# A change to a kernel

A Trainium2 kernel in Tile. Each change is traced through the code before it is run; then its result is given, and at the end why.

## The inputs

From the reference program:

~~~python
D_MODEL = 2048
BATCH = 1
SEQ = 256
DEPTH = 1
MIX_WIDTH = D_MODEL
ATTN_WIDTH = MIX_WIDTH // 2
CONV_WIDTH = MIX_WIDTH - ATTN_WIDTH
DIFF_HEAD_DIM = 64
DIFF_V_DIM = 2 * DIFF_HEAD_DIM
N_DIFF_HEADS = ATTN_WIDTH // DIFF_V_DIM
IN_COLS = 3 * ATTN_WIDTH + 2 * CONV_WIDTH
CONV_KERNEL = 31
D_FF = 5632
ROPE_THETA = 10000.0
Q_BLOCK = 128
RMS_EPS = 1e-6
LN_EPS = 1e-5
FFN_RESIDUAL_WEIGHT = 0.5
N_MOD = 9
POS_OFFSET_MAX = 1024
kernel_name = 'hybrid_diffattn_conformer_macaron_block'
_drawn_inputs = setup_inputs
def setup_inputs(seed: int = 0) -> dict:
    key = jax.random.key(seed)
    ks = jax.random.split(key, 32)
    f32 = jnp.float32
    D, F, L = D_MODEL, D_FF, DEPTH
    def nrm(k, shape, s):
        return jax.random.normal(k, shape, f32) * s
    gate_offset = jnp.repeat(jnp.tile(jnp.array([0.0, 0.0, 1.0], f32), 3), D)
    positions = (jnp.arange(SEQ, dtype=jnp.int32)[None, :]
                 + jax.random.randint(ks[2], (BATCH, 1), 0, POS_OFFSET_MAX, dtype=jnp.int32))
    return {
        'x': nrm(ks[0], (BATCH, SEQ, D), 1.0),
        'c': nrm(ks[1], (BATCH, D), 1.0),
        'positions': positions,
        'w_ada': nrm(ks[3], (L, D, N_MOD * D), 0.1 * D ** -0.5),
        'b_ada': nrm(ks[4], (L, N_MOD * D), 0.02) + gate_offset,
        'ffn1_norm': 1.0 + nrm(ks[5], (L, D), 0.02),
        'ffn1_w_gu': nrm(ks[6], (L, D, 2 * F), D ** -0.5),
        'ffn1_w_down': nrm(ks[7], (L, F, D), F ** -0.5),
        'mix_norm': 1.0 + nrm(ks[8], (L, D), 0.02),
        'w_in': nrm(ks[9], (L, D, IN_COLS), D ** -0.5),
        'q_norm': 1.0 + nrm(ks[10], (L, DIFF_HEAD_DIM), 0.02),
        'k_norm': 1.0 + nrm(ks[11], (L, DIFF_HEAD_DIM), 0.02),
        'lambda_q1': nrm(ks[12], (L, DIFF_HEAD_DIM), 0.1),
        'lambda_k1': nrm(ks[13], (L, DIFF_HEAD_DIM), 0.1),
        'lambda_q2': nrm(ks[14], (L, DIFF_HEAD_DIM), 0.1),
        'lambda_k2': nrm(ks[15], (L, DIFF_HEAD_DIM), 0.1),
        'subln': 1.0 + nrm(ks[16], (L, DIFF_V_DIM), 0.02),
        'conv_w': nrm(ks[17], (L, CONV_KERNEL, CONV_WIDTH), CONV_KERNEL ** -0.5),
        'conv_b': nrm(ks[18], (L, CONV_WIDTH), 0.02),
        'conv_ln_g': 1.0 + nrm(ks[19], (L, CONV_WIDTH), 0.02),
        'conv_ln_b': nrm(ks[20], (L, CONV_WIDTH), 0.02),
        'w_out': nrm(ks[21], (L, MIX_WIDTH, D), MIX_WIDTH ** -0.5),
        'ffn2_norm': 1.0 + nrm(ks[22], (L, D), 0.02),
        'ffn2_w_gu': nrm(ks[23], (L, D, 2 * F), D ** -0.5),
        'ffn2_w_down': nrm(ks[24], (L, F, D), F ** -0.5),
    }
def setup_inputs(seed=0):
    import zlib
    import numpy as np
    out = dict(_drawn_inputs(seed))
    spreads = {}
    factors = {'ffn1_norm': 5.569,
     'mix_norm': 3.45,
     'q_norm': 6.116,
     'k_norm': 6.576,
     'lambda_q2': 200.0,
     'subln': 155.055,
     'conv_b': 14.206,
     'conv_ln_g': 179.092,
     'conv_ln_b': 186.564,
     'ffn2_norm': 29.802,
     'lambda_q1': 3.284}
    for name, (base, spread) in spreads.items():
        noise = np.random.default_rng([zlib.crc32(name.encode()), seed]).standard_normal(out[name].shape)
        drawn = base * np.exp(spread * noise) if base else spread * noise
        out[name] = __import__('jax').numpy.asarray(drawn.astype(out[name].dtype))
    for name, factor in factors.items():
        out[name] = (out[name] * factor).astype(out[name].dtype)
    return out
~~~

## The kernel

This version passes the check below. Parts that the changes do not touch are left out, as marked.

~~~python
from collections import deque
from contextlib import ExitStack, nullcontext
import numpy as np
import concourse.bass as bass
import concourse.tile as tile
from concourse import mybir
from concourse._compat import with_exitstack
F32 = mybir.dt.float32
F32R = mybir.dt.float32r
BF16 = mybir.dt.bfloat16
I32 = mybir.dt.int32
AF = mybir.ActivationFunctionType
ALU = mybir.AluOpType
AX = mybir.AxisListType
P = 128
D = 2048
S = 256
NT = 2
KT = 16
F = 5632
NCH = 22
NFT = 44
H = 8
DH = 64
CK = 31
UNITS = 3
PRE = 3
DVE_COLS = 2
SOONER = 150
AHEAD = 3
EXT = (1,) * 8 + (2,) * 4 + (3,) * 3
LOADS = [(0,), (1,), (2, 3), (4, 5), (6, 7)] + [(c,) for c in range(8, NCH)]
BY_TILE = 5
X_BEHIND = 2
AGAIN = [4, 5, 6]
EARLY = [[3, 8, 9], [4, 5, 6], [7, 10, 11], [12, 13, 14]]
EARLY_3 = [13, 14]
DUE = ((8, 4), (16, 6), (22, 8), (57, 16), (108, 24), (151, 32))
TAPS = (6, 5, 6, 6, 6, 6, 8, 6, 6, 6)
TAPS_OUT = 12
WIDE = tuple(range(CK - 9, CK - 1))
RMS_EPS = 1e-6
LN_EPS = 1e-5
LAM_INIT = 0.8 - 0.6 * float(np.exp(-0.3 * 0))
NEG = -1e30
_COLS = {}
def _cols():
    pos = 0
    for name, n in (("c", KT), ("bada", 144), ("ident", P), ("n1", 16), ("nm", 16), ("n2", 16), ("convw", 8 * CK),
                    ("convb", 8), ("lng", 8), ("lnb", 8), ("subln", 1), ("qn", DH), ("kn", DH), ("lam", 4 * DH),
                    ("inv", 32), ("mask", P)):
        _COLS[name] = (pos, n)
        pos += n
    return pos
NCOLS = _cols()
@with_exitstack
def block_kernel(ctx: ExitStack, tc: tile.TileContext, x_in, pos_in, w_ada, small, w_gu1, w_dn1,
                 w_in, w_out, w_gu2, w_dn2, out):
    nc = tc.nc
    const = ctx.enter_context(tc.tile_pool(name="const", bufs=1))
    blkp = ctx.enter_context(tc.tile_pool(name="blkp", bufs=28))
    rawp = ctx.enter_context(tc.tile_pool(name="rawp", bufs=4))
    whp = ctx.enter_context(tc.tile_pool(name="whp", bufs=4))
    wlp = ctx.enter_context(tc.tile_pool(name="wlp", bufs=4))
    tmpp = ctx.enter_context(tc.tile_pool(name="tmpp", bufs=6))
    smp = ctx.enter_context(tc.tile_pool(name="smp", bufs=8))
    dramp = ctx.enter_context(tc.tile_pool(name="dramp", bufs=1, space=bass.MemoryType.DRAM))
    accp = ctx.enter_context(tc.tile_pool(name="accp", bufs=6, space=bass.MemoryType.PSUM))
    tpp = ctx.enter_context(tc.tile_pool(name="tpp", bufs=2, space=bass.MemoryType.PSUM))
    uid = [0]
    def nm(s):
        uid[0] += 1
        return f"{s}_{uid[0]}"
    def blk(shape, dtype=F32):
        return blkp.tile(shape, dtype, tag="blk", name=nm("blk"))
    def tmp(shape, dtype=F32):
        return tmpp.tile(shape, dtype, tag="tmp", name=nm("tmp"))
    def sm(shape, tag="sm"):
        return smp.tile(shape, F32, tag=tag, name=nm(tag))
    def acc_tile(shape=(P, 512)):
        return accp.tile(list(shape), F32, tag="acc", name=nm("acc"))
    def tp_tile(shape=(P, 512)):
        return tpp.tile(list(shape), F32, tag="tp", name=nm("tp"))
    cst = const.tile([P, NCOLS], F32, name="cst")
    pos_i = const.tile([P, NT], I32, name="pos_i")
    xall = const.tile([P, NT, D], F32, name="xall")
    x = [xall[:, :, n * 512:(n + 1) * 512] for n in range(4)]
    first_cols = _COLS["nm"][0]
    nc.sync.dma_start(out=cst[:, :first_cols], in_=small[:, :first_cols])
    def load_x(t):
        return nc.sync.dma_start(out=xall[:, t, :], in_=x_in[t * P:(t + 1) * P, :])
    load_x(0)
    def col(name):
        p0, n = _COLS[name]
        return cst[:, p0:p0 + n]
    ident = col("ident")
    c_col = const.tile([P, KT], F32, name="c_col")
    identb = const.tile([P, P], BF16, name="identb")
    maskb = const.tile([P, P], BF16, name="maskb")
    half = const.tile([P, 8], F32, name="half")
    nc.gpsimd.memset(half, -0.5)
    nc.scalar.activation(out=c_col, in_=col("c"), func=AF.Silu)
    c_bc = const.tile([P, D], F32, name="c_bc")
    for i in range(4):
# ... lines 105 to 108 left out
        nc.scalar.copy(out=c_bc[:, i * 512:(i + 1) * 512], in_=pc)
    def rstd_of(ss, n, count, eps):
        nc.vector.tensor_scalar(out=ss, in0=ss, scalar1=1.0 / count, scalar2=eps, op0=ALU.mult, op1=ALU.add)
        nc.gpsimd.tensor_tensor(out=ss, in0=ss, in1=half[:, :n], op=ALU.pow)
    bg = deque()
    def fill(n):
        while n > 0 and bg:
            units, fn = bg.popleft()
            fn()
            n -= units
    def drain():
        fill(1000)
    later = []
    def after_tiles(n, fn):
        later.append([n, fn])
    def tick():
        for e in later:
            e[0] -= 1
        while later and later[0][0] <= 0:
            later.pop(0)[1]()
    def flush():
        while later:
            later.pop(0)[1]()
    ada_cols = {}
    def ada(j):
        g = j // 8
        if g not in ada_cols:
            ada_cols[g] = const.tile([P, 8], F32, name=f"ada{g}")
        raw = rawp.tile([P, D], F32, tag="raw", name=nm("raw"))
        nc.sync.dma_start(out=raw, in_=w_ada[j])
        nc.vector.tensor_tensor_reduce(out=raw, in0=raw, in1=c_bc, scale=1.0, scalar=0.0, op0=ALU.mult,
                                       op1=ALU.add, accum_out=ada_cols[g][:, j % 8:j % 8 + 1])
        if j % 2 == 1:
            p0, o = _COLS["bada"][0] + j - 1, j % 8 - 1
            nc.vector.tensor_add(out=ada_cols[g][:, o:o + 2], in0=ada_cols[g][:, o:o + 2], in1=cst[:, p0:p0 + 2])
    ada_next = [2]
    credit = [0.0]
    def ada_until(j):
        while ada_next[0] < j:
            ada(ada_next[0])
            ada_next[0] += 1
    def ada_due(rows):
        r0, j0 = DUE[0]
        for r, j in DUE[1:]:
            if rows <= r:
                ada_until(j0 + int((j - j0) * (rows - r0) / (r - r0)))
                return
            r0, j0 = r, j
        ada_until(j0)
    def ada_share(r, limit):
        credit[0] += r
        while credit[0] >= 1.0:
            credit[0] -= 1.0
            if ada_next[0] < limit:
                ada(ada_next[0])
                ada_next[0] += 1
    mods = {}
    scales = const.tile([P, 3 * KT], F32, name="scales")
    def modulation(base, k, norm):
        if (base, k) not in mods:
            j = base + 2 * k
            ada_until(j + 2)
            a = ada_cols[j // 8]
            G = scales[:, base // 3 + k:base // 3 + k + 1]
            nc.vector.scalar_tensor_tensor(out=G, in0=a[:, j % 8:j % 8 + 1], scalar=1.0, in1=col(norm)[:, k:k + 1],
                                           op0=ALU.add, op1=ALU.mult)
            mods[base, k] = (G, a[:, j % 8 + 1:j % 8 + 2])
        return mods[base, k]
    def first_modulation():
        ada_cols[0] = const.tile([P, 8], F32, name="ada0")
# ... lines 179 to 194 left out
    def gate(base, scale):
        ada_until(base + 16)
        g = sm([P, KT], "gate")
        for i in range(2):
            nc.vector.tensor_scalar(out=g[:, 8 * i:8 * i + 8], in0=ada_cols[base // 8 + i], scalar1=scale,
                                    scalar2=None, op0=ALU.mult)
        res = []
        def rest():
            tp = tp_tile()
            nc.tensor.transpose(tp[:KT, :P], g, ident)
            row = tmp([KT, P])
            nc.scalar.copy(out=row, in_=tp[:KT, :P])
            line = dramp.tile([KT, P], F32, name=nm("gate_line"))
            nc.sync.dma_start(out=line, in_=row)
            for pr in range(2):
                b = blk([P, 2, 512])
                src = line[8 * pr:8 * pr + 8, :].rearrange("k p -> (k p)").partition_broadcast(P)
                nc.sync.dma_start(out=b.rearrange("p a b -> p (a b)"), in_=src)
                res.extend((b[:, 0, :], b[:, 1, :]))
        after_tiles(1, rest)
        return res
    w_dma = [None]
    def w_tile(src, held=False, ks=(0, 4), small_raw=False):
        k0, n = ks[0], ks[1] - ks[0]
        src = src.rearrange("p (k n) -> p k n", k=4)
        if not small_raw:
            raw = rawp.tile([P, 4, 512], F32, tag="raw", name=nm("raw"))
            w_dma[0] = nc.sync.dma_start(out=raw[:, :n, :], in_=src[:, k0:k0 + n, :])
        views = {}
        for h in range(0, n, 2):
            m = min(2, n - h)
            if small_raw:
                part = blk([P, 2, 512])
                w_dma[0] = nc.sync.dma_start(out=part[:, :m, :], in_=src[:, k0 + h:k0 + h + m, :])
                rw = part[:, :m, :]
            else:
                rw = raw[:, h:h + m, :]
            hi = blk([P, 2, 512], F32R) if held else whp.tile([P, 2, 512], F32R, tag="whi", name=nm("whi"))
            nc.scalar.copy(out=hi[:, :m, :], in_=rw)
            lo = blk([P, 2, 512], F32R) if held else wlp.tile([P, 2, 512], F32R, tag="wlo", name=nm("wlo"))
            nc.vector.tensor_sub(out=lo[:, :m, :], in0=rw, in1=hi[:, :m, :].bitcast(F32))
            for j in range(m):
                views[k0 + h + j] = (hi[:, j, :], lo[:, j, :])
        return lambda j: views[j]
    def w_first(cs, held):
        n = len(cs)
        raw = blk([P, 2, 512])
        w_dma[0] = nc.sync.dma_start(out=raw[:, :n, :], in_=w_gu1[cs[0]:cs[0] + n, 0].rearrange("c p n -> p c n")[:, :, :512])
        hi = blk([P, 2, 512], F32R) if held else whp.tile([P, 2, 512], F32R, tag="whi", name=nm("whi"))
        lo = blk([P, 2, 512], F32R) if held else wlp.tile([P, 2, 512], F32R, tag="wlo", name=nm("wlo"))
        def split():
            nc.scalar.copy(out=hi[:, :n, :], in_=raw[:, :n, :])
            nc.vector.tensor_sub(out=lo[:, :n, :], in0=raw[:, :n, :], in1=hi[:, :n, :].bitcast(F32))
        return [lambda j, i=i: (hi[:, i, :], lo[:, i, :]) for i in range(n)], split
    def mm3(acc, a, w, start, stop, lo_last=False):
        ah, al = a
        wh, wl = w
        nc.tensor.matmul(acc, ah, wh, start=start, stop=False)
        if lo_last:
            nc.tensor.matmul(acc, al, wh, start=False, stop=False)
            return nc.tensor.matmul(acc, ah, wl, start=False, stop=stop)
        nc.tensor.matmul(acc, ah, wl, start=False, stop=False)
        return nc.tensor.matmul(acc, al, wh, start=False, stop=stop)
    last_mm = [None]
    def behind(t):
        return tc.issue_after(last_mm[0].ins) if t else nullcontext()
    def mm_tile(accs, w, act, k0, start, stop, ts=(0, 1), ks=(0, 4)):
        for j in range(*ks):
            for t in ts:
                last_mm[0] = mm3(accs[t], act(k0 + j, t), w(j), start and j == ks[0], stop and j == ks[1] - 1)
        tick()
    def split_from_psum(tp, hi, lo):
        nc.scalar.copy(out=hi, in_=tp)
        nc.vector.tensor_sub(out=lo, in0=tp, in1=hi.bitcast(F32))
    def square_sum(n, t, dst, vec=False):
        q = tmp([P, 512])
        if vec:
            nc.vector.tensor_tensor_reduce(out=q, in0=x[n][:, t, :], in1=x[n][:, t, :], scale=1.0, scalar=0.0,
                                           op0=ALU.mult, op1=ALU.add, accum_out=dst[:, t, n:n + 1])
            return
        nc.scalar.activation(out=q, in_=x[n][:, t, :], func=AF.Square, accum_out=dst[:, t, n:n + 1])
    class Norm:
        def __init__(self, base, norm, ss_, dve_cols=2):
            self.base, self.norm, self.ss, self.dve_cols = base, norm, ss_, dve_cols
            self.r = [None] * NT
            self.hh, self.hl = [None] * 4, [None] * 4
            self.done = set()
            self.open = {}
        def rstd(self, t):
            r = sm([P, 1], "rstd")
            nc.vector.tensor_reduce(out=r, in_=self.ss[:, t, :], axis=AX.X, op=ALU.add)
            rstd_of(r, 1, D, RMS_EPS)
            self.r[t] = r
        def begin(self, kb, t, vec):
            if self.r[t] is None:
                self.rstd(t)
            if self.hh[kb] is None:
                self.hh[kb], self.hl[kb] = blk([P, 4, S], F32R), blk([P, 4, S], F32R)
            xn = tmp([P, 512])
            if vec:
                nc.vector.tensor_scalar(out=xn, in0=x[kb][:, t, :], scalar1=self.r[t], scalar2=None, op0=ALU.mult)
            else:
                nc.scalar.activation(out=xn, in_=x[kb][:, t, :], func=AF.Identity, scale=self.r[t])
            return xn
        def transposed(self, xn):
            tp = tp_tile((P, 4, P))
            for j in range(4):
                nc.tensor.transpose(tp[:, j, :], xn[:, j * P:(j + 1) * P], ident)
            return tp, tmp([P, 4, P])
        def tile(self, src, hf, dst):
            k, ts = dst
            G, SH = modulation(self.base, k, self.norm)
            hi = self.hh[k // 4][:, k % 4, ts]
            nc.scalar.activation(out=hi, in_=src, func=AF.Identity, scale=G, bias=SH)
            nc.vector.tensor_scalar(out=hf, in0=src, scalar1=G, scalar2=SH, op0=ALU.mult, op1=ALU.add)
            self.last = nc.vector.tensor_sub(out=self.hl[k // 4][:, k % 4, ts], in0=hf, in1=hi.bitcast(F32))
        def begin_first(self):
            self.hh[0], self.hl[0] = blk([P, 4, S], F32R), blk([P, 4, S], F32R)
            tps = [tp_tile((P, 2, S)) for _ in range(2)]
            self.raws = [tps[j // 2][:, j % 2, :] for j in range(4)]
        def begin_sums(self, t):
            self.done.add((0, t))
            for n in range(4):
                square_sum(n, t, self.ss, n % 2 == 1)
            self.rstd(t)
        def begin_norm(self, t):
            self.xn = tmp([P, 512])
            nc.scalar.activation(out=self.xn, in_=x[0][:, t, :], func=AF.Identity, scale=self.r[t])
        def begin_transposes(self, t):
            for j in range(4):
                nc.tensor.transpose(self.raws[j][:, t * P:(t + 1) * P], self.xn[:, j * P:(j + 1) * P], ident)
        def piece(self, kb, t, fine=False):
            if (kb, t) in self.done:
                return
            self.done.add((kb, t))
            xn = self.begin(kb, t, fine)
            if fine:
                tp, hf = self.transposed(xn)
                for j in range(4):
                    self.tile(tp[:, j, :], hf[:, j, :], (4 * kb + j, slice(t * P, (t + 1) * P)))
                return
            self.open[kb, t] = xn
            after_tiles(1, lambda: self.complete(kb, t))
        def complete(self, kb, t):
            if (kb, t) not in self.open:
                return
            tp, hf = self.transposed(self.open.pop((kb, t)))
            hi = self.hh[kb][:, :, t * P:(t + 1) * P]
            lo = self.hl[kb][:, :, t * P:(t + 1) * P]
            for j in range(4):
                G, SH = modulation(self.base, 4 * kb + j, self.norm)
                if j < self.dve_cols:
                    nc.vector.tensor_scalar(out=hf[:, j, :], in0=tp[:, j, :], scalar1=G, scalar2=SH, op0=ALU.mult,
                                            op1=ALU.add)
                else:
                    nc.scalar.activation(out=hf[:, j, :], in_=tp[:, j, :], func=AF.Identity, scale=G, bias=SH)
            nc.scalar.copy(out=hi, in_=hf)
            nc.vector.tensor_sub(out=lo, in0=hf, in1=hi.bitcast(F32))
        def act(self, k, t):
            self.complete(k // 4, t)
            sl_ = (slice(None), k % 4, slice(t * P, (t + 1) * P))
            return self.hh[k // 4][sl_], self.hl[k // 4][sl_]
    HOLD = 3
    HOLD_DN = 3
    def ffn(st, w_gu, w_dn, gate_base, ada_a, ada_b, nxt, again, early, early_3):
        base = st.base
        act = st.act
        rows = [0]
        def ada_a_share(n):
            rows[0] += n
            if base == 0:
                ada_due(rows[0])
            else:
                ada_share(ada_a[0] * n / 4, ada_a[1])
        parts = [None] * NCH
        last_part = [None]
        def stage_a(c, w, accs, ts, n=4):
            mm_tile(accs, w, act, 0, True, True, ts, (0, n))
            if parts[c] is None:
                parts[c] = blk([P, NT, 512])
            for t in ts:
                last_part[0] = nc.scalar.copy(out=parts[c][:, t, :], in_=accs[t])
        def pieces(after=None):
            for kb in range(1, 4 if after and not any(e < 4 for e in ext) else 3):
                if ada_next[0] >= base + 8 * kb + 8:
                    with tc.issue_after(after.ins) if after else nullcontext():
                        for t in range(NT):
                            st.piece(kb, t)
        ext = [4] * NCH
        if not st.done:
            begun = [0]
            ws = {}
            def load(i):
                cs = LOADS[i]
                if ext[cs[0]] == 1:
                    views, split = w_first(cs, X_BEHIND < i < BY_TILE)
                    ws.update(zip(cs, views))
                    if i < BY_TILE:
                        return split
                    split()
                else:
                    ws[cs[0]] = w_tile(w_gu[cs[0], 0], False, (0, ext[cs[0]]), ext[cs[0]] < 4)
            def begin_ready():
                while begun[0] < 4 and base + 2 * begun[0] + 2 <= ada_next[0]:
                    st.tile(st.raws[begun[0]], tmp([P, S]), (begun[0], slice(0, S)))
                    begun[0] += 1
            for c in range(NCH):
                ext[c] = EXT[c] if c < len(EXT) else 4
            st.begin_first()
            st.begin_sums(0)
# ... lines 405 to 407 left out
            begun[0] = 1
            split = []
            for i in range(BY_TILE):
                split.append(load(i))
                if i == X_BEHIND:
                    with tc.issue_after(w_dma[0].ins):
                        w_dma[0] = load_x(1)
                rows[0] += len(LOADS[i])
            last_load = w_dma[0]
            def first(t):
                st.tile(st.raws[0][:, t * P:(t + 1) * P], tmp([P, P]), (0, slice(t * P, (t + 1) * P)))
            def products(i, t):
                for c in LOADS[i]:
                    acc = acc_tile()
                    mm3(acc, act(0, t), ws[c](0), True, True, i > 0 and t == 0)
                    if parts[c] is None:
                        parts[c] = blk([P, NT, 512])
                    last_part[0] = nc.scalar.copy(out=parts[c][:, t, :], in_=acc)
# ... lines 426 to 464 left out
        else:
# ... lines 466 to 471 left out
            for c in range(3, NCH):
# ... lines 473 to 475 left out
                pieces()
        def segments(c, first, last):
            left = [(0, (ext[c], 4))] if first == 0 and ext[c] < 4 else []
            return left + [(pc, (0, 4)) for pc in range(max(first, 1), last)]
        def add_part(c, accs):
            for t in range(NT):
                nc.vector.tensor_add(out=parts[c][:, t, :], in0=accs[t], in1=parts[c][:, t, :])
# ... lines 483 to 492 left out
        for i_g, g in enumerate(early):
# ... lines 494 to 498 left out
            for c in g:
                accs[c] = [acc_tile() for _ in range(NT)]
                begun_[c] = ext[c] < 4
                if ext[c] < 4:
                    w = w_tile(w_gu[c, 0], False, (ext[c], 4))
                    mm_tile(accs[c], w, act, 0, True, False, (0, 1), (ext[c], 4))
                    ada_a_share(4 - ext[c])
                    ext[c] = 4
                    pieces(last_part[0])
            for c in g:
                upto = 3 if c in early_3 else 2
                for pc in range(1, upto):
                    ada_until(base + 8 * pc + 8)
                    pieces(last_part[0])
                    w = w_tile(w_gu[c, pc])
                    mm_tile(accs[c], w, act, 4 * pc, pc == 1 and not begun_[c], pc == upto - 1)
                    ada_a_share(4)
                add_part(c, accs[c])
                start_of[c] = upto
        aT = [None] * NCH
        def finish(c, accs):
            p = parts[c]
            for t in range(NT):
                nc.vector.tensor_add(out=p[:, t, :], in0=accs[t], in1=p[:, t, :])
                nc.scalar.activation(out=p[:, t, :256], in_=p[:, t, :256], func=AF.Silu)
                nc.vector.tensor_mul(out=p[:, t, 256:], in0=p[:, t, :256], in1=p[:, t, 256:])
            def rest():
                tp = tp_tile((P, 2, S))
                for t in range(NT):
                    for i in range(2):
                        nc.tensor.transpose(tp[:, i, t * P:(t + 1) * P], p[:, t, 256 + i * P:256 + (i + 1) * P],
                                            ident)
                a = blk([P, 2, 2, S], F32R)
                split_from_psum(tp, a[:, 0], a[:, 1])
                aT[c] = a
            after_tiles(1, rest)
        groups = [[0, 1, 2]] + [[c] for c in range(3, NCH)]
        pend = []
        for g in groups:
            accs = {c: [acc_tile() for _ in range(NT)] for c in g}
            for i, (pc, ks) in enumerate(segments(g[0], start_of[g[0]], 4)):
                ada_until(base + 8 * pc + 8)
                pieces(last_part[0])
                for c in g:
                    w = w_tile(w_gu[c, pc], False, ks)
                    mm_tile(accs[c], w, act, 4 * pc, i == 0, pc == 3, (0, 1), ks)
                    ext[c] = 4
                    if len(g) > 1:
                        ada_a_share(ks[1] - ks[0])
                        pieces(last_part[0])
                    else:
                        ada_share(ada_b[0], ada_b[1])
                    if i == 0:
                        while pend:
                            finish(*pend.pop(0))
            for c in g:
                pend.append((c, accs[c]))
        def a_act(k, t):
            a = aT[k // 2]
            return a[:, 0, k % 2, t * P:(t + 1) * P], a[:, 1, k % 2, t * P:(t + 1) * P]
        gbc = None
        def evac_last(n, acc, t):
            for h in range(2):
                cs = slice(256 * h, 256 * h + 256)
                m = tmp([P, 256])
                nc.vector.tensor_mul(out=m, in0=acc[:, cs], in1=gbc[n][:, cs])
                nc.vector.tensor_add(out=x[n][:, t, cs], in0=x[n][:, t, cs], in1=m)
                nc.sync.dma_start(out=out[t * P:(t + 1) * P, n * 512 + 256 * h:n * 512 + 256 * h + 256],
                                  in_=x[n][:, t, cs])
        def evac(n, accs, ts=(0, 1)):
            for t in ts:
                if nxt is None and n == 3 and t == 1:
                    evac_last(n, accs[t], t)
                    continue
                m = tmp([P, 512])
                nc.vector.tensor_mul(out=m, in0=accs[t], in1=gbc[n])
                nc.vector.tensor_add(out=x[n][:, t, :], in0=x[n][:, t, :], in1=m)
                if nxt is None:
                    nc.sync.dma_start(out=out[t * P:(t + 1) * P, n * 512:(n + 1) * 512], in_=x[n][:, t, :])
                else:
                    square_sum(n, t, nxt.ss)
        prev = None
        for n in range(4):
            accs = [acc_tile() for _ in range(NT)]
            held = []
            for pc in range(11):
                hold = n == 3 and pc >= 11 - HOLD_DN
                w = w_tile(w_dn[n, pc], hold and pc > 11 - HOLD_DN)
                ada_share(ada_b[0], ada_b[1])
                if hold:
                    held.append((pc, w))
                    continue
                mm_tile(accs, w, a_act, 4 * pc, pc == 0, pc == 10)
                if pc == 0:
                    while pend:
                        finish(*pend.pop(0))
                    if prev is not None:
                        evac(*prev)
                        prev = None
                if n == 0 and pc == 6 and nxt is norm_m:
                    attention_constants()
                if n == 0 and pc == 2:
                    gbc = gate(gate_base, 0.5)
            if held:
                if nxt is not None:
                    ada_until(nxt.base + 32)
                for t in range(NT):
                    with behind(t):
                        for pc, w in held:
                            mm_tile(accs, w, a_act, 4 * pc, pc == 0, pc == 10, (t,))
                    evac(n, accs, (t,))
                    if nxt is not None:
                        nxt.piece(0, t, True)
            prev = (n, accs)
    gcs = {}
    nlam = const.tile([P, 1], F32, name="nlam")
    sl = const.tile([P, 1], F32, name="sl")
    lsum = const.tile([P, 2], F32, name="lsum")
    def attention_constants():
        nc.vector.tensor_copy(out=identb, in_=ident)
        nc.vector.tensor_copy(out=maskb, in_=col("mask"))
        pos_f = const.tile([P, NT], F32, name="pos_f")
        nc.vector.tensor_copy(out=pos_f, in_=pos_i)
        ang = const.tile([P, NT, 32], F32, name="ang")
        for t in range(NT):
            nc.vector.tensor_scalar(out=ang[:, t, :], in0=col("inv"), scalar1=pos_f[:, t:t + 1], scalar2=None,
                                    op0=ALU.mult)
        trig = tmp([P, 2, NT, 32])
        two_pi = 2.0 * np.pi
        pieces, rest = [], two_pi
        for bits in (5, 13, 21):
            v = float(np.floor(rest * 2.0 ** bits) / 2.0 ** bits)
            pieces.append(v)
            rest -= v
        pieces.append(float(np.float32(rest)))
        magic = 1.5 * 2.0 ** 23
        for i, (quarter, shift) in enumerate(((0.25, np.pi / 2), (0.0, 0.0))):
# ... lines 636 to 648 left out
        for name, sc in (("qn", 0.125), ("kn", 1.0)):
            g = col(name)
            gc = const.tile([P, NT, DH], F32, name=f"gc_{name}")
            gs = const.tile([P, NT, DH], F32, name=f"gs_{name}")
# ... lines 653 to 676 left out
    def conv_tap(cc, i, j):
        ct = 2 * cc + i
        y = ytile[ct // 4][:, ct % 4, :]
        p0 = _COLS["convw"][0] + ct * CK + j
        w = cst[:, p0:p0 + 1]
        d = CK - 1 - j
        u = uT[cc][:, i, :S - d]
        if d == 0:
            b0 = _COLS["convb"][0] + ct
            nc.scalar.activation(out=y, in_=u, func=AF.Identity, scale=w, bias=cst[:, b0:b0 + 1])
        else:
            nc.vector.scalar_tensor_tensor(out=y[:, d:], in0=u, scalar=w, in1=y[:, d:], op0=ALU.mult, op1=ALU.add)
    def conv_wide(b, j):
        d = CK - 1 - j
        pr = blk([P, 4, S])
        for i in range(4):
            p0 = _COLS["convw"][0] + (4 * b + i) * CK + j
            nc.scalar.activation(out=pr[:, i, d:], in_=uT[2 * b + i // 2][:, i % 2, :S - d], func=AF.Identity,
                                 scale=cst[:, p0:p0 + 1])
        nc.vector.tensor_add(out=ytile[b][:, :, d:], in0=pr[:, :, d:], in1=ytile[b][:, :, d:])
# ... lines 697 to 722 left out
    def qk_chunk(name, g, accs):
# ... lines 724 to 732 left out
        def transposed(t, A):
            tp = tp_tile((P, 4, P))
            Af = A.rearrange("p h d -> p (h d)")
            for i in range(4):
                nc.tensor.transpose(tp[:, i, :], Af[:, i * P:(i + 1) * P], ident)
            ts = slice(t * P, (t + 1) * P)
            if name == "q":
                nc.scalar.copy(out=dst[:, :, ts], in_=tp)
            else:
                nc.scalar.copy(out=dst[0][:DH, :, ts], in_=tp[:DH])
                nc.scalar.copy(out=dst[1][DH:, :, ts], in_=tp[DH:])
        for t in range(NT):
# ... lines 745 to 752 left out
            A = tmp([P, 8, DH])
            nc.vector.tensor_mul(out=A, in0=a3, in1=gc[:, t, :].unsqueeze(1).to_broadcast([P, 8, DH]))
            B = tmp([P, 8, DH])
# ... lines 756 to 765 left out
    def v_chunk(g, accs):
        v = blk([P, NT, 512])
        for t in range(NT):
            nc.scalar.copy(out=v[:, t, :], in_=accs[t])
        vv[g] = v
# ... lines 771 to 799 left out
        def rest():
            tp = tp_tile((P, 2, P))
            for kb in range(nk):
                nc.tensor.transpose(tp[:, kb, :], pr[:, 0, kb * P:(kb + 1) * P], ident)
            if hh_ == 0:
                aTs_of[g, qb] = blk([P, 4, 2, P])
            nc.scalar.copy(out=aTs_of[g, qb][:, hh_, :nk, :], in_=tp[:, :nk, :])
            aTs_done.add((g, qb, hh_))
# ... lines 808 to 810 left out
        while (g, qb, hh_) not in aTs_done:
# ... lines 812 to 828 left out
            def rest():
                tp2 = tp_tile((P, 4, P))
                for i in range(4):
                    nc.tensor.transpose(tp2[:, i, :], on[:, i, :], ident)
                if mh[g] is None:
                    mh[g], ml[g] = blk([P, 4, S], F32R), blk([P, 4, S], F32R)
                ts = slice(qb * P, (qb + 1) * P)
                hi = mh[g][:, :, ts]
                nc.scalar.activation(out=hi, in_=tp2, func=AF.Identity, scale=sl)
                nc.vector.scalar_tensor_tensor(out=ml[g][:, :, ts], in0=tp2, scalar=sl, in1=hi.bitcast(F32),
                                               op0=ALU.mult, op1=ALU.subtract)
                m_parts[g] += 1
            after_tiles(1 + g, rest)
    def conv_ln():
        ones = tmp([P, 1])
        nc.gpsimd.memset(ones, 1.0 / 1024.0)
        def channel_mean(src):
            s4 = blk([P, 4, S])
            nc.vector.tensor_add(out=s4, in0=src[0], in1=src[1])
# ... lines 848 to 851 left out
            def mean():
                m = tp_tile((P, NT))
                for t in range(NT):
                    nc.tensor.matmul(m[:, t:t + 1], s1[:, t * P:(t + 1) * P], ones, start=True, stop=True)
                return m
            return mean
        def spread(v):
            r = tp_tile((P, S))
            for t in range(NT):
                nc.tensor.transpose(r[:, t * P:(t + 1) * P], v[:, t:t + 1].to_broadcast([P, P]), ident)
            return r
        def sooner(stage, arg):
            with tc.high_priority(offset=SOONER):
                stage(arg)
        def stage1():
            summed = channel_mean(ytile)
            after_tiles(1, lambda: sooner(stage2, summed))
        def stage2(summed):
            mv = sm([P, NT], "rv")
            nc.vector.tensor_copy(out=mv, in_=summed())
            mean = spread(mv)
            sqs = []
            for b in range(2):
                nc.vector.tensor_sub(out=ytile[b], in0=ytile[b], in1=mean.unsqueeze(1).to_broadcast([P, 4, S]))
                q = blk([P, 4, S])
                nc.scalar.activation(out=q, in_=ytile[b], func=AF.Square)
                sqs.append(q)
            summed = channel_mean(sqs)
            after_tiles(1, lambda: sooner(stage3, summed))
        def stage3(summed):
            rv = sm([P, NT], "rv")
            nc.vector.tensor_scalar(out=rv, in0=summed(), scalar1=LN_EPS, scalar2=None, op0=ALU.add)
            nc.gpsimd.tensor_tensor(out=rv, in0=rv, in1=half[:, :NT], op=ALU.pow)
            after_tiles(1, lambda: sooner(stage4, rv))
        def stage4(rv):
            rs = spread(rv)
            for b in range(2):
                nc.vector.tensor_mul(out=ytile[b], in0=ytile[b], in1=rs.unsqueeze(1).to_broadcast([P, 4, S]))
                g0, b0 = _COLS["lng"][0] + 4 * b, _COLS["lnb"][0] + 4 * b
                for i in range(4):
                    nc.scalar.activation(out=ytile[b][:, i, :], in_=ytile[b][:, i, :], func=AF.Silu,
                                         scale=cst[:, g0 + i:g0 + i + 1], bias=cst[:, b0 + i:b0 + i + 1])
                mh[2 + b], ml[2 + b] = blk([P, 4, S], F32R), blk([P, 4, S], F32R)
                nc.scalar.copy(out=mh[2 + b], in_=ytile[b])
                nc.vector.tensor_sub(out=ml[2 + b], in0=ytile[b], in1=mh[2 + b].bitcast(F32))
                m_parts[2 + b] = NT
# ... lines 898 to 914 left out
    pend = []
    first = [(c, w_tile(w_in[c, 0], c > 0), [acc_tile() for _ in range(NT)]) for c in range(HOLD)]
    for t in range(NT):
        for c, w, accs in first:
# ... lines 919 to 923 left out
        accs = first[ci][2] if ci < HOLD else [acc_tile() for _ in range(NT)]
# ... lines 925 to 947 left out
    def attention_step(n):
        for _ in range(n):
            if probs:
                attn_probs(*probs.popleft())
            elif avq:
                attn_av(*avq.popleft())
    def m_act(k, t):
        return mh[k // 4][:, k % 4, t * P:(t + 1) * P], ml[k // 4][:, k % 4, t * P:(t + 1) * P]
    def evac_out(n, accs, ts=(0, 1)):
        for t in ts:
            m = tmp([P, 512])
            nc.vector.tensor_mul(out=m, in0=accs[t], in1=gbc[n])
            nc.vector.tensor_add(out=x[n][:, t, :], in0=x[n][:, t, :], in1=m)
            square_sum(n, t, norm2.ss)
    accs = {}
    def out_tile(n, pc, w, start, stop):
        if start:
            accs[n] = [acc_tile() for _ in range(NT)]
        mm_tile(accs[n], w, m_act, 4 * pc, start, stop)
    gbc = None
# ... lines 968 to 982 left out
    held = [(pc, w_tile(w_out[3, pc], True)) for pc in range(1, 4)]
# ... lines 984 to 986 left out
    for t in range(NT):
        with behind(t):
            for pc, w in held:
                mm_tile(accs[3], w, m_act, 4 * pc, False, pc == 3, (t,))
        evac_out(3, accs[3], (t,))
        norm2.piece(0, t, True)
    ffn(norm2, w_gu2, w_dn2, 128, (0.78, 128), (0.5, 144), None, [], [[3], [4], [5]], [])
def _f(a):
    return np.ascontiguousarray(a)
def _layout(inputs):
    g = {k: np.asarray(v) for k, v in inputs.items()}
    def cols(v, n):
        return v.reshape(n, P).T
    order = []
    for sh, sc, gt in ((0, 1, 2), (3, 4, 5), (6, 7, 8)):
        for k in range(KT):
            order += [(sc, k), (sh, k)]
        order += [(gt, k) for k in range(KT)]
    rows = [m * KT + k for m, k in order]
    w_ada = g["w_ada"][0].T.reshape(144, P, D)[rows]
    b_ada = g["b_ada"][0].reshape(144, P)[rows].T
    def rep(v):
        return np.broadcast_to(v.reshape(1, -1), (P, v.size))
    inv = (10000.0 ** (-np.arange(0, DH, 2, dtype=np.float64) / DH)).astype(np.float32)
    mask = np.where(np.arange(P)[None, :] <= np.arange(P)[:, None], 0.0, NEG).astype(np.float32)
    conv_w = g["conv_w"][0].T.reshape(8, P, CK).transpose(1, 0, 2).reshape(P, 8 * CK)
    parts = {
        "c": cols(g["c"][0], KT), "bada": b_ada, "n1": cols(g["ffn1_norm"][0], 16), "nm": cols(g["mix_norm"][0], 16),
        "n2": cols(g["ffn2_norm"][0], 16), "convw": conv_w, "convb": cols(g["conv_b"][0], 8),
        "lng": cols(g["conv_ln_g"][0], 8), "lnb": cols(g["conv_ln_b"][0], 8), "subln": cols(g["subln"][0], 1),
# ... lines 1017 to 1020 left out
    small = np.concatenate([parts[n] for n in _COLS], axis=1)
    def tiles(w, cols_list):
        k = w.shape[0]
        w4 = w.reshape(k // 512, 4, P, -1)
        res = np.empty((len(cols_list), k // 512, P, 4, 512), w.dtype)
        for i, cl in enumerate(cols_list):
            o = 0
            for a, b in cl:
                res[i, :, :, :, o:o + b - a] = w4[..., a:b].transpose(0, 2, 1, 3)
                o += b - a
        return res.reshape(len(cols_list), k // 512, P, 2048)
    gu = [[(256 * c, 256 * c + 256), (F + 256 * c, F + 256 * c + 256)] for c in range(NCH)]
    dn = [[(512 * n, 512 * n + 512)] for n in range(4)]
    wi = [[(3072 + 256 * c, 3328 + 256 * c), (4096 + 256 * c, 4352 + 256 * c)] for c in range(4)]
    for m, hg in ((0, 0), (1, 0), (0, 1), (1, 1), (2, 0), (2, 1)):
        wi.append([(1024 * m + 512 * hg, 1024 * m + 512 * hg + 512)])
    return {
        "x": _f(g["x"][0]), "positions": _f(g["positions"][0].reshape(NT, P).T),
        "w_ada": _f(w_ada), "small": _f(small),
        "w_gu1": tiles(g["ffn1_w_gu"][0], gu), "w_dn1": tiles(g["ffn1_w_down"][0], dn),
        "w_in": tiles(g["w_in"][0], wi), "w_out": tiles(g["w_out"][0], dn),
        "w_gu2": tiles(g["ffn2_w_gu"][0], gu), "w_dn2": tiles(g["ffn2_w_down"][0], dn),
    }
def kernel(**inputs):
    import concourse.bacc as bacc
    from concourse.bass_utils import run_bass_kernel_spmd
    nc = bacc.Bacc("TRN2", target_bir_lowering=False, num_devices=1, dynamic_dma_scratch_size=1024)
    arrays, args = {}, []
    for name, a in _layout(inputs).items():
        arrays[f"in_{name}_dram"] = a
        args.append(nc.dram_tensor(f"in_{name}_dram", a.shape, mybir.dt.from_np(a.dtype), kind="ExternalInput").ap())
    o = nc.dram_tensor("out_0_dram", (S, D), F32, kind="ExternalOutput").ap()
    with tile.TileContext(nc) as tc:
        block_kernel(tc, *args, o)
    r = run_bass_kernel_spmd(nc, [arrays], core_ids=[0])
    return r.results[0]["out_0_dram"].reshape(1, S, D)
~~~

## The check

Each version is built for the chip and then run in the instruction-level simulator with its race detector on. The run must end, and the outputs must be finite and agree with the reference within bounds. A version can fail by a data race, a semaphore race, a deadlock, NaN or inf, wrong values, a read of memory that it has not written, or a refusal by the build. The simulator fills memory that was never written with NaN and refuses most reads of bytes that still belong to an earlier tile. Tile gives a tile its slot at its first write; tiles of one tag take their slots in the order in which the code first writes them, while other ready work may be reordered; a deadlock over slots is found when the kernel is built.

## Change 1, to the kernel above

~~~diff
--- before.py
+++ after.py
@@ -39,6 +39,8 @@
 TAPS = (6, 5, 6, 6, 6, 6, 8, 6, 6, 6)
 TAPS_OUT = 12
 WIDE = tuple(range(CK - 9, CK - 1))
+SEVEN = (3, 5, 8, 10, 13, 15, 17)
+KEPT = 4
 RMS_EPS = 1e-6
 LN_EPS = 1e-5
 LAM_INIT = 0.8 - 0.6 * float(np.exp(-0.3 * 0))
@@ -356,6 +358,147 @@
             return self.hh[k // 4][sl_], self.hl[k // 4][sl_]
     HOLD = 3
     HOLD_DN = 3
+    def down_strassen(w_dn, aT, a_act, gate_of, evac_last, share, pend, finish):
+        order = ((0, 0), (0, 1), (1, 0), (1, 1))
+        kept = {}
+        def sums_of(c):
+            if c in kept:
+                return kept[c]
+            a = aT[c]
+            full = tmp([P, 2, S])
+            nc.vector.tensor_add(out=full, in0=a[:, 0].bitcast(F32), in1=a[:, 1].bitcast(F32))
+            a11, a21, a12, a22 = full[:, 0, :P], full[:, 0, P:], full[:, 1, :P], full[:, 1, P:]
+            q = tmp([P, 4, P])
+            nc.vector.tensor_add(out=q[:, 0], in0=a21, in1=a22)
+            nc.vector.tensor_sub(out=q[:, 1], in0=q[:, 0], in1=a11)
+            nc.vector.tensor_sub(out=q[:, 2], in0=a11, in1=a21)
+            nc.vector.tensor_sub(out=q[:, 3], in0=a12, in1=q[:, 1])
+            keep = SEVEN.index(c) < KEPT
+            if keep:
+                sp = blk([P, 2, 4, P], F32R)
+                hi, lo = sp[:, 0], sp[:, 1]
+            else:
+                hi, lo = tmp([P, 4, P], F32R), tmp([P, 4, P], F32R)
+            nc.scalar.copy(out=hi, in_=q)
+            nc.vector.tensor_sub(out=lo, in0=q, in1=hi.bitcast(F32))
+            res = [(hi[:, i], lo[:, i]) for i in range(4)]
+            if keep:
+                kept[c] = res
+            return res
+        def split(src, n):
+            hi = whp.tile([P, 2, 512], F32R, tag="whi", name=nm("whi"))
+            lo = wlp.tile([P, 2, 512], F32R, tag="wlo", name=nm("wlo"))
+            nc.scalar.copy(out=hi[:, :n, :], in_=src)
+            nc.vector.tensor_sub(out=lo[:, :n, :], in0=src, in1=hi[:, :n, :].bitcast(F32))
+            return [(hi[:, i, :], lo[:, i, :]) for i in range(n)]
+        gbc = None
+        todo = []
+        plain = [acc_tile() for _ in range(4)]
+        for np_ in range(2):
+            seven = [None] * 4
+            held = []
+            def place(i, np_=np_):
+                t, n = order[i][0], 2 * np_ + order[i][1]
+                return t, n, x[n][:, t, :]
+            def final(i, acc, place=place):
+                t, n, xs = place(i)
+                m = tmp([P, 512])
+                nc.vector.tensor_mul(out=m, in0=acc, in1=gbc[n])
+                nc.vector.tensor_add(out=xs, in0=xs, in1=m)
+            def store(i, place=place):
+                t, n, xs = place(i)
+                nc.sync.dma_start(out=out[t * P:(t + 1) * P, n * 512:(n + 1) * 512], in_=xs)
+            for c in range(NCH):
+                share()
+                first, last = c == 0, c == NCH - 1
+                if c in SEVEN:
+                    raw = rawp.tile([P, 4, 512], F32, tag="raw", name=nm("raw"))
+                    nc.sync.dma_start(out=raw, in_=w_dn[np_, c].rearrange("p (k n) -> p k n", k=4))
+                    s1, s2, s3, s4 = sums_of(c)
+                    (b11,) = split(raw[:, 0:1, :], 1)
+                    b21, b22 = split(raw[:, 2:4, :], 2)
+                    nc.vector.tensor_sub(out=raw[:, 0:2, :], in0=raw[:, 1:4:2, :], in1=raw[:, 0:2, :])
+                    t1, t3 = split(raw[:, 0:2, :], 2)
+                    nc.vector.tensor_sub(out=raw[:, 3, :], in0=raw[:, 3, :], in1=raw[:, 0, :])
+                    nc.vector.tensor_sub(out=raw[:, 2, :], in0=raw[:, 2, :], in1=raw[:, 3, :])
+                    t4, t2 = split(raw[:, 2:4, :], 2)
+                    go, end = c == SEVEN[0], c == SEVEN[-1]
+                    if go:
+                        if np_ == 0:
+                            seven = [acc_tile(), acc_tile(), tp_tile(), tp_tile()]
+                        else:
+                            seven = [acc_tile() for _ in range(4)]
+                    mm3(seven[0], a_act(2 * c, 0), b11, go, end)
+                    mm3(plain[0], a_act(2 * c + 1, 0), b21, False, False)
+                    mm3(plain[1], s4, b22, False, False)
+                    mm3(seven[1], s1, t1, go, end)
+                    mm3(seven[3], s3, t3, go, end)
+                    mm3(seven[2], s2, t2, go, end)
+                    mm3(plain[2], a_act(2 * c + 1, 1), t4, False, False)
+                    tick()
+                    if end:
+                        p1, p5, p6, p7 = seven
+                        u = [tmp([P, 512]) for _ in range(5)]
+                        last_pair = np_ == 1
+                        nc.scalar.copy(out=u[0], in_=p1)
+                        nc.vector.tensor_add(out=u[4], in0=p6, in1=u[0])
+                        def step_1(u=u, p5=p5):
+                            nc.vector.tensor_add(out=u[1], in0=p5, in1=u[4])
+                        def step_2(u=u, p7=p7):
+                            nc.vector.tensor_add(out=u[2], in0=p7, in1=u[4])
+                        def step_3(u=u, p5=p5):
+                            nc.vector.tensor_add(out=u[3], in0=p5, in1=u[2])
+                        def add(i, u=u):
+                            t, n, xs = place(i)
+                            nc.vector.tensor_mul(out=u[i], in0=u[i], in1=gbc[n])
+                            nc.vector.tensor_add(out=xs, in0=xs, in1=u[i])
+                        if last_pair:
+                            todo += [lambda: (step_1(), add(0), add(1)), lambda: (step_2(), step_3(), add(2)),
+                                     lambda: add(3)]
+                        else:
+                            todo += [step_1, step_2, step_3]
+                    continue
+                w = w_tile(w_dn[np_, c])
+                if np_ == 1 and c >= NCH - 2:
+                    held.append((c, w))
+                    if todo:
+                        todo.pop(0)()
+                    continue
+                for k in range(2):
+                    for i, (t, n) in enumerate(order):
+                        mm3(plain[i], a_act(2 * c + k, t), w(2 * k + n), first and k == 0, last and k == 1)
+                tick()
+                if first and np_ == 0:
+                    while pend:
+                        finish(*pend.pop(0))
+                    gbc = gate_of()
+                if todo:
+                    todo.pop(0)()
+            if np_ == 0:
+                while todo:
+                    todo.pop(0)()
+                def done(i, acc, u, place=place):
+                    t, n, xs = place(i)
+                    nc.vector.tensor_add(out=u, in0=acc, in1=u)
+                    nc.vector.tensor_mul(out=u, in0=u, in1=gbc[n])
+                    nc.vector.tensor_add(out=xs, in0=xs, in1=u)
+                    nc.sync.dma_start(out=out[t * P:(t + 1) * P, n * 512:(n + 1) * 512], in_=xs)
+                todo += [lambda p=plain, u=u: (done(0, p[0], u[0]), done(1, p[1], u[1])),
+                         lambda p=plain, u=u: (done(2, p[2], u[2]), done(3, p[3], u[3]))]
+                plain = [acc_tile(), acc_tile(), tp_tile(), tp_tile()]
+                continue
+            assert not todo
+            for i, (t, n) in enumerate(order):
+                with tc.issue_after(last_mm[0].ins) if i else nullcontext():
+                    for c, w in held:
+                        for k in range(2):
+                            last_mm[0] = mm3(plain[i], a_act(2 * c + k, t), w(2 * k + n), False,
+                                             c == NCH - 1 and k == 1)
+                if i < 3:
+                    final(i, plain[i])
+                    store(i)
+                else:
+                    evac_last(2 + n, plain[i], t, gbc[2 + n])
     def ffn(st, w_gu, w_dn, gate_base, ada_a, ada_b, nxt, again, early, early_3):
         base = st.base
         act = st.act
@@ -557,26 +700,24 @@
             a = aT[k // 2]
             return a[:, 0, k % 2, t * P:(t + 1) * P], a[:, 1, k % 2, t * P:(t + 1) * P]
         gbc = None
-        def evac_last(n, acc, t):
+        def evac_last(n, acc, t, g):
             for h in range(2):
                 cs = slice(256 * h, 256 * h + 256)
                 m = tmp([P, 256])
-                nc.vector.tensor_mul(out=m, in0=acc[:, cs], in1=gbc[n][:, cs])
+                nc.vector.tensor_mul(out=m, in0=acc[:, cs], in1=g[:, cs])
                 nc.vector.tensor_add(out=x[n][:, t, cs], in0=x[n][:, t, cs], in1=m)
                 nc.sync.dma_start(out=out[t * P:(t + 1) * P, n * 512 + 256 * h:n * 512 + 256 * h + 256],
                                   in_=x[n][:, t, cs])
         def evac(n, accs, ts=(0, 1)):
             for t in ts:
-                if nxt is None and n == 3 and t == 1:
-                    evac_last(n, accs[t], t)
-                    continue
                 m = tmp([P, 512])
                 nc.vector.tensor_mul(out=m, in0=accs[t], in1=gbc[n])
                 nc.vector.tensor_add(out=x[n][:, t, :], in0=x[n][:, t, :], in1=m)
-                if nxt is None:
-                    nc.sync.dma_start(out=out[t * P:(t + 1) * P, n * 512:(n + 1) * 512], in_=x[n][:, t, :])
-                else:
-                    square_sum(n, t, nxt.ss)
+                square_sum(n, t, nxt.ss)
+        if nxt is None:
+            down_strassen(w_dn, aT, a_act, lambda: gate(gate_base, 0.5), evac_last, lambda: ada_share(*ada_b),
+                          pend, finish)
+            return
         prev = None
         for n in range(4):
             accs = [acc_tile() for _ in range(NT)]
@@ -1039,7 +1180,8 @@
         "w_ada": _f(w_ada), "small": _f(small),
         "w_gu1": tiles(g["ffn1_w_gu"][0], gu), "w_dn1": tiles(g["ffn1_w_down"][0], dn),
         "w_in": tiles(g["w_in"][0], wi), "w_out": tiles(g["w_out"][0], dn),
-        "w_gu2": tiles(g["ffn2_w_gu"][0], gu), "w_dn2": tiles(g["ffn2_w_down"][0], dn),
+        "w_gu2": tiles(g["ffn2_w_gu"][0], gu), "w_dn2": _f(g["ffn2_w_down"][0].reshape(NCH, 2, P, 2, 2, 512).transpose(3, 0, 2, 1, 4, 5)
+                    .reshape(2, NCH, P, 2048)),
     }
 def kernel(**inputs):
     import concourse.bacc as bacc
~~~

### Trace

1. Hunks in order.
 - Constants `SEVEN` and `KEPT = 4`.
 - New `down_strassen`: takes slots of tags tmp (6), blk (28), whi and wlo (4 each), raw (4), acc (6 banks) and tp (2 banks), and writes `x` and `out`.
 - `evac_last` takes the gate as `g`.
 - `evac` loses its `nxt is None` arms, and `ffn` returns early after `down_strassen`.
 - `_layout` gives `w_dn2` a new order, shape (2, 22, 128, 2048).

2. Layout. Does a weight index match its use? `reshape(NCH, 2, P, 2, 2, 512).transpose(3, 0, 2, 1, 4, 5)` has input axes chunk, k half, partition, column pair, n, 512 and output axes pair, chunk, partition, k, n, 512. 22·2·128 = 5632 rows and 2·2·512 = 2048 columns. So slice `2 * k + n` of `w_dn[np_, c]` holds b11, b12, b21, b22 at 0 to 3. Plain chunks use `a_act(2 * c + k, t), w(2 * k + n)`, which agrees. `plain` follows `order`: C11, C12, C21, C22, t first.

3. Left sums. `full` is hi plus lo of `aT[c]`, axes k then token. `full[:, 0, P:]` is k0, t1, hence a21; a12 and a22 follow. q0 = a21+a22, q1 = q0−a11, q2 = a11−a21, q3 = a12−q1. These are the Winograd S1 to S4.

4. Right sums, edited in place in `raw`. b11, b21 and b22 are split first. Then `raw[:, 0:2]` = `raw[:, 1:4:2]` − `raw[:, 0:2]`: slice 0 becomes b12−b11 (T1), slice 1 becomes b22−b12 (T3).
 Is slice 1 overwritten before it is read as in0? Output slice 0 consumes raw1 in the first 512 elements; slice 1 is written only with the next 512, each reading its own element. The Trainium skill says `tensor_tensor` has no 2-port mode, so the halves are not streamed together; the overlap is harmless.
 Next raw3 = b22−T1 = T2, and raw2 = b21−T2 = −T4. `t4, t2 = split(raw[:, 2:4, :], 2)` gives −T4 and T2. The earlier splits read raw before these writes, and Tile tracks write-after-read on the tile.

5. Products. seven[0] = a11·b11 (P1), seven[1] = S1·T1 (P5), seven[2] = S2·T2 (P6), seven[3] = S3·T3 (P7), unpacked as `p1, p5, p6, p7`. plain[0] gets a12·b21, plain[1] S4·b22, plain[2] −a22·T4.
 Evacuation: u0 = P1, u4 = P1+P6, u1 = u4+P5, u2 = u4+P7, u3 = u2+P5. Hence C11 = u0+plain0, C12 = u1+P3, C21 = u2−P4, C22 = u3. All four signs agree with Winograd, and `done(i)` and `add(i)` pair u[i] with plain[i].

6. Accumulation flags. plain starts at c=0, k=0, which is not in SEVEN. Chunk 3 adds with False, False, and the stop comes at c=21, k=1, on pair 1 inside the held loop. seven starts at 3 and stops at 17. Each tile is a whole 2 KiB bank, so no start clears another group's bits.

7. PSUM slots. At entry acc holds chunk 21's two tiles; `plain` takes four, making 6. After c=0 `finish` reads those two. At c=3 `seven` takes the two freed accs and both tps.
 Does anything want tp between c=3 and c=17? `finish`'s rest and `gate`'s rest each use `tp_tile`; both are queued after c=0's tick with count 1 and run at c=1's tick. Nothing is queued afterwards.
 After c=17, P1 and P6 are read at once, and P5 and P7 by `step_1` to `step_3` at c=18, 19, 20. Pair 1's `plain` then takes acc, acc, tp, tp, exactly those four banks, while the old plain waits for `done`, popped at c=0 and c=1. Pair 1's `seven` needs four accs at c=3, which are the old plain's banks. The maximum is 6 and 2. No cycle: each release is issued before the write needing it.

8. tmp slots. Kept chunks use full and q only. Chunks 13, 15, 17 use full, q, hi, lo, released by their own subtractions and matmuls. At c=17 the five u's come after that chunk's matmuls, none of which needs a u. u4 is freed after step_2; u0 to u3 stay live into pair 1, leaving two slots. They are freed at c=0 and c=1, and the next tmp use is at c=13, since 3, 5, 8, 10 are kept. In pair 1, u is consumed by c=20, before `final`'s m tiles. No wait is circular.

9. blk slots. Is 28 enough? During the down phase: 22 aT, 2 gate tiles, 4 kept `[P, 2, 4, P]` tiles of 4096 bytes, the same size as other blk tiles. Sum 28. The norm's hh/hl end with chunk 21's gate-up products, and parts[21] ends with its rest at c=1. First kept write is at c=3. The old held down-weights, which took blk slots, no longer exist here. It fits exactly, with none to spare.

10. Weight slots. A SEVEN chunk has four `split` calls, four whi and four wlo, all live until its products; earlier tiles are released by earlier matmuls. Held c=20 and 21 use two each, four in all, and nothing follows them. raw: one per chunk, plus ada rows, which `gate`'s `ada_until(144)` has finished.

11. Names bound late. `place`, `final`, `store` and `done` carry defaults; `np_=np_` is fixed in `place`. `add` reads the current `place` and is called only in pair 1. The pair-1 lambdas read `step_1` to `step_3` of that same pass. `gbc` is a list filled by gate's rest at c=1, first indexed in pair 1's c=0.
 `todo` in pair 1: three entries popped at c=18, 19 and, through the held branch, 20, so `assert not todo` holds. `last_mm[0]` is set at i=0 before use in `issue_after` at i=1.

12. Output. Pair 0 stores all four blocks in `done`. Pair 1 adds u into x, then `final` adds plain and `store` stores blocks 0 to 2. Block 3 has t=1, n=1, so `evac_last(3, plain[3], 1, gbc[3])` writes columns 1536 on. Each block is stored once, after both additions.

13. Operands. Each DVE add has at most one PSUM input (`p6` with `u[0]`, `p5` with `u[4]`, `acc` with `u`). GpSimd gets no PSUM operand. F32R stationary operands are written into F32R tiles by the ACT copy and DVE subtraction, as `w_tile` writes its moving operands. `raw[:, 1:4:2, :]` is a stepped free-dimension view of two rows, a legal pattern.

14. Numerics. S and T are fp32 sums split into hi and lo again, so only al·wl is dropped; the Winograd sums enlarge rounding a few times over seven of 22 chunks. That should remain small beside the bounds, though the bounds themselves are not printed.

15. Forecast. No fault was found. The riskiest new access is the exact-fit blk and PSUM reuse; `keep = SEVEN.index(c) < KEPT` and the pops of `todo` at c=0 and 1 close it. What remains uncertain is tolerance and the builder's handling of the stepped overlapping view. A pass is expected.

Verdict before the run: it passes the check (chance of passing: 86 in 100).

### Result

The version passed the check.

## Why change 1 passed

A near version produced NaN or inf:

~~~text
output 0 (1, 256, 2048): relative error nan (under 2e-2 is asked for); farthest at (0, 0, 0): nan for -513.4195556640625; 262144 of 524288 elements are not finite
~~~

From that version to this one (the hunks that bear on the fault; 5 others are left out):

~~~diff
--- before.py
+++ after.py
@@ -381,18 +393,20 @@
             return [(hi[:, i, :], lo[:, i, :]) for i in range(n)]
         gbc = None
+        todo = []
         plain = [acc_tile() for _ in range(4)]
         for np_ in range(2):
-            ns = (2 * np_, 2 * np_ + 1)
             seven = [None] * 4
-            part = [None] * 4
             held = []
-            def final(i, acc, gbc=None):
-                t, n = order[i][0], ns[order[i][1]]
+            def place(i, np_=np_):
+                t, n = order[i][0], 2 * np_ + order[i][1]
+                return t, n, x[n][:, t, :]
+            def final(i, acc, place=place):
+                t, n, xs = place(i)
                 m = tmp([P, 512])
                 nc.vector.tensor_mul(out=m, in0=acc, in1=gbc[n])
-                nc.vector.tensor_add(out=x[n][:, t, :], in0=x[n][:, t, :], in1=m)
-            def store(i):
-                t, n = order[i][0], ns[order[i][1]]
-                nc.sync.dma_start(out=out[t * P:(t + 1) * P, n * 512:(n + 1) * 512], in_=x[n][:, t, :])
+                nc.vector.tensor_add(out=xs, in0=xs, in1=m)
+            def store(i, place=place):
+                t, n, xs = place(i)
+                nc.sync.dma_start(out=out[t * P:(t + 1) * P, n * 512:(n + 1) * 512], in_=xs)
             for c in range(NCH):
                 share()
@@ -450,26 +469,35 @@
                         mm3(plain[i], a_act(2 * c + k, t), w(2 * k + n), first and k == 0, last and k == 1)
                 tick()
-                if first:
+                if first and np_ == 0:
                     while pend:
                         finish(*pend.pop(0))
-                    if np_ == 0:
-                        gbc = gate_of()
-                    else:
-                        for i in range(4):
-                            final_0(i, done[i])
-                            store_0(i)
+                    gbc = gate_of()
+                if todo:
+                    todo.pop(0)()
             if np_ == 0:
-                done, plain = plain, [acc_tile(), acc_tile(), tp_tile(), tp_tile()]
-                final_0, store_0 = (lambda i, acc, f=final: f(i, acc, gbc)), store
+                while todo:
+                    todo.pop(0)()
+                def done(i, acc, u, place=place):
+                    t, n, xs = place(i)
+                    nc.vector.tensor_add(out=u, in0=acc, in1=u)
+                    nc.vector.tensor_mul(out=u, in0=u, in1=gbc[n])
+                    nc.vector.tensor_add(out=xs, in0=xs, in1=u)
+                    nc.sync.dma_start(out=out[t * P:(t + 1) * P, n * 512:(n + 1) * 512], in_=xs)
+                todo += [lambda p=plain, u=u: (done(0, p[0], u[0]), done(1, p[1], u[1])),
+                         lambda p=plain, u=u: (done(2, p[2], u[2]), done(3, p[3], u[3]))]
+                plain = [acc_tile(), acc_tile(), tp_tile(), tp_tile()]
                 continue
+            assert not todo
             for i, (t, n) in enumerate(order):
-                for c, w in held:
-                    for k in range(2):
-                        last_mm[0] = mm3(plain[i], a_act(2 * c + k, t), w(2 * k + n), False, c == NCH - 1 and k == 1)
+                with tc.issue_after(last_mm[0].ins) if i else nullcontext():
+                    for c, w in held:
+                        for k in range(2):
+                            last_mm[0] = mm3(plain[i], a_act(2 * c + k, t), w(2 * k + n), False,
+                                             c == NCH - 1 and k == 1)
                 if i < 3:
-                    final(i, plain[i], gbc)
+                    final(i, plain[i])
                     store(i)
                 else:
-                    evac_last(ns[n], plain[i], t, gbc[ns[n]])
+                    evac_last(2 + n, plain[i], t, gbc[2 + n])
     def ffn(st, w_gu, w_dn, gate_base, ada_a, ada_b, nxt, again, early, early_3):
         base = st.base
~~~

The place most easily broken is the evacuation of pair 0's `plain`, which is traced only while pair 1 runs. It must still address columns 0 to 1023. `def place(i, np_=np_)` freezes the pair index, and `def done(i, acc, u, place=place)` freezes that `place`. At pair 1's c = 0 and c = 1 the two lambdas therefore store the four blocks of n = 0 and 1.

The near version's `final` and `store` read `ns` through the closure, and `ns = (2 * np_, 2 * np_ + 1)` is rebound to (2, 3) before `final_0(i, done[i])` and `store_0(i)` run. The default `f=final` keeps the function but not its `ns`. Pair 0's `plain` sums then go into x[2] and x[3], and the stores go to columns 1024 to 2047.

No other line stores columns 0 to 1023, so they keep the simulator's NaN. The message fits: 256 × 1024 = 262144 elements not finite, with (0, 0, 0) named. By the same count the other half is finite; by the code it should be wrong, which the message does not show. The deciding rule is Python's late lookup of closed-over names, visible in the code, together with the check's NaN fill.

The trace in hindsight. The forecast was right. Step 11 decided it: "`np_=np_` is fixed in `place`", with `done` carrying that `place`; step 12 then counts every block stored once. Recounted: 22 + 2 + 4 = 28 blk slots; four whi and four wlo in a SEVEN chunk; the pops at c = 18, 19, 20 and then at c = 0, 1; six acc and two tp banks. Step 15 ranked the slot reuse above the late-bound names, where the near version broke. Step 14 guessed at the bounds; the message gives 2e-2, and the pass settles tolerance and the build of the stepped view in the simulator. A run on the chip is not run.

To carry over. When a loop over output halves defers one pass's evacuation into the next, check that every index the deferred function reads is bound by default argument or is not rebound, and count that each output block is stored.
